# A change to a kernel

A Trainium2 kernel in raw Bass. Each change is traced through the code before it is run; then its result is given, and at the end why.

## The inputs

From the reference program:

~~~python
D_MODEL = 1024
BATCH = 1
SEQ = 256
DEPTH = 2
LRU_WIDTH = 512
LRU_BLOCKS = 8
LRU_BLOCK = LRU_WIDTH // LRU_BLOCKS
LRU_C = 8.0
CONV_WIDTH = 4
RWKV_HEADS = 8
RWKV_HEAD = 64
RWKV_WIDTH = RWKV_HEADS * RWKV_HEAD
W_LORA = 64
A_LORA = 64
G_LORA = 128
LN_X_EPS = 1e-5 * RWKV_HEAD
MLSTM_HEADS = 8
MLSTM_HEAD = 128
MLSTM_WIDTH = MLSTM_HEADS * MLSTM_HEAD
MLSTM_CHUNK = 128
D_FF = 2816
N_EXPERTS = 8
TOP_K = 2
EXPERT_BLOCK = 256
RMS_EPS = 1e-6
EVEN_IN = 2 * LRU_WIDTH + 3 * RWKV_WIDTH + W_LORA + A_LORA + G_LORA
ODD_IN = 2 * MLSTM_WIDTH + 2 * MLSTM_HEADS
kernel_name = 'hybrid_rglru_rwkv7_mlstm_moe'
~~~

The reference program's inputs, by name, type and shape:

~~~text
x: float32 [1, 256, 1024]
l0_norm_mix: float32 [1024]
l0_w_in: float32 [1024, 2816]
l0_conv_w: float32 [4, 512]
l0_conv_b: float32 [512]
l0_gate_a_w: float32 [8, 64, 64]
l0_gate_a_b: float32 [512]
l0_gate_x_w: float32 [8, 64, 64]
l0_gate_x_b: float32 [512]
l0_lru_lambda: float32 [512]
l0_shift_mu: float32 [1792]
l0_w0: float32 [512]
l0_w_up: float32 [64, 512]
l0_a0: float32 [512]
l0_a_up: float32 [64, 512]
l0_g_up: float32 [128, 512]
l0_k_k: float32 [512]
l0_k_a: float32 [512]
l0_r_k: float32 [8, 64]
l0_ln_x_w: float32 [512]
l0_ln_x_b: float32 [512]
l0_w_out: float32 [1024, 1024]
l0_norm_ffn: float32 [1024]
l0_ffn_w1: float32 [1024, 2816]
l0_ffn_w3: float32 [1024, 2816]
l0_ffn_w2: float32 [2816, 1024]
l1_norm_mix: float32 [1024]
l1_w_in: float32 [1024, 2064]
l1_conv_w: float32 [4, 1024]
l1_conv_b: float32 [1024]
l1_wq: float32 [8, 128, 128]
l1_wk: float32 [8, 128, 128]
l1_wv: float32 [8, 128, 128]
l1_ig_b: float32 [8]
l1_fg_b: float32 [8]
l1_mh_norm_w: float32 [1024]
l1_w_out: float32 [1024, 1024]
l1_norm_ffn: float32 [1024]
l1_router: float32 [1024, 8]
l1_moe_w1: float32 [8, 1024, 2816]
l1_moe_w3: float32 [8, 1024, 2816]
l1_moe_w2: float32 [8, 2816, 1024]
final_norm: float32 [1024]
~~~

## The kernel

This version passes the check below. Parts that the changes do not touch are left out, as marked.

~~~python
from contextlib import ExitStack
import numpy as np
import concourse.bass as bass
from concourse import mybir
ALU = mybir.AluOpType
ACT = mybir.ActivationFunctionType
AX = mybir.AxisListType
F32 = mybir.dt.float32
I32 = mybir.dt.int32
U32 = mybir.dt.uint32
U8 = mybir.dt.uint8
P = 128
T = 256
D = 1024
KD = D // P
CH = T // P
F = 2816
NF = F // P
RS = NF // 2
GROUPS = [(0, 4), (4, 8), (8, 11)]
E = 8
HD = 64
LV = 7
# ... lines 24 to 29 stand in the diff
                  ("l0_gate_x_b", 4), ("l0_lru_lambda", 4), ("l0_shift_mu", 14), ("l0_w0", 4),
                  ("l0_a0", 4), ("l0_k_k", 4), ("l0_k_a", 4), ("l0_r_k", 4), ("l0_ln_x_w", 4),
                  ("l0_ln_x_b", 4), ("l0_norm_ffn", 8), ("l1_norm_mix", 8), ("l1_conv_w", 32),
                  ("l1_conv_b", 8), ("l1_mh_norm_w", 8), ("l1_norm_ffn", 8), ("final_norm", 8)]:
    VECS[_name] = NV
    NV += _n
IDENT, BLK, ONES, MEAN_D, MEAN_H, BLKM, SU, IU, SL, IOTA, ROWS, EPS = [P * i for i in range(12)]
# ... lines 37 to 61 left out
def hybrid_rglru_rwkv7_mlstm_moe(nc, A, out):
    ctx = ExitStack()
    with ctx:
        def sb(name, shape, dt=F32):
            return ctx.enter_context(nc.sbuf_tensor(name, shape, dt))
        def sem(name):
            return ctx.enter_context(nc.semaphore(name))
        REG = RS * D
        W = sb("W", [P, 3 * REG])
        RA, RB, RC = 0, REG, 2 * REG
        x = sb("x", [P, KD, T])
        xn = sb("xn", [P, KD, T])
        SN = 12900
        S = sb("S", [P, SN])
# ... lines 76 to 80 left out
        ps = ctx.enter_context(nc.psum_tensor("ps", [P, 8, 512], F32))
        def view(buf, start, pattern, /, **dims):
            n = 1
            for v in dims.values():
                n *= v
            return buf[:, start:start + n].rearrange(pattern, **dims)
        def col(name, j):
            return vec[:, VECS[name] + j:VECS[name] + j + 1]
        def con(at, rows=slice(0, P), n=P):
            return cf[rows, at:at + n]
        WIN_BLOCKS = [(20, 2), (12, 4), (8, 4), (16, 4), (0, 4), (4, 4)]
        win = []
        at = RA
# ... lines 94 to 102 left out
        at = 0
        def take(n):
            nonlocal at
            at += n
            assert at <= SN
            return at - n
# ... lines 109 to 151 left out
        w1r = view(W, RA, "p (k n) -> p k n", k=KD, n=RS * P)
        w3r = view(W, RB, "p (k n) -> p k n", k=KD, n=RS * P)
        w2r = view(W, RC, "p (s n) -> p s n", s=RS, n=D)
# ... lines 155 to 166 left out
        at = 0
# ... lines 168 to 173 left out
        enm = view(S, take(512), "p (b t) -> p b t", b=2, t=T)
        CN = view(S, take(512), "p (b t) -> p b t", b=2, t=T)
        kw = view(S, take(256), "p (b t) -> p b t", b=2, t=P)
        qsc = view(S, take(256), "p (b t) -> p b t", b=2, t=P)
        den = view(S, take(512), "p (b t) -> p b t", b=2, t=T)
        wts = S[:, take(8):][:, 0:8]
        gtok = view(S, take(16), "p (c h) -> p c h", c=CH, h=8)
        at0 = take(10 * T)
# ... lines 182 to 207 stand in the diff
        sq_done, mean_done, root_done, xn_done = sem("sq_done"), sem("mean_done"), sem("root_done"), sem("xn_done")
        zeroed = sem("zeroed")
        proj, part, mixed, lgact = sem("proj"), sem("part"), sem("mixed"), sem("lgact")
        omm_done, lora_act, kk_sq, kk_sum, kk_root, kk_ready = [sem(n) for n in
            ("omm_done", "lora_act", "kk_sq", "kk_sum", "kk_root", "kk_ready")]
        z_done, sg_done, am_done, a_done, g_done, g_out, cum_done, e_done = [sem(n) for n in
            ("z_done", "sg_done", "am_done", "a_done", "g_done", "g_out", "cum_done", "e_done")]
        lam_exp, lam_in, sp4_done = sem("lam_exp"), sem("lam_in"), sem("sp4_done")
        conv0, lgate, lgate_out, lth, lth_in, lroot, y_lru = [sem(n) for n in
            ("conv0", "lgate", "lgate_out", "lth", "lth_in", "lroot", "y_lru")]
        ops_done, tr_done, tr_out, pair_done, pair_out, xt_init = [sem(n) for n in
            ("ops_done", "tr_done", "tr_out", "pair_done", "pair_out", "xt_init")]
        zmm, zcp, xmm, xcp = sem("zmm"), sem("zcp"), sem("xmm"), sem("xcp")
        nv_done, nv_out, u_done, u_out, st_done, st_out, y_done, y_out = [sem(n) for n in
            ("nv_done", "nv_out", "u_done", "u_out", "st_done", "st_out", "y_done", "y_out")]
        ln_mm, ln_c, ln_sq, ln_root, bonus_mm, y_rw = [sem(n) for n in
            ("ln_mm", "ln_c", "ln_sq", "ln_root", "bonus_mm", "y_rw")]
        wo_done, res_done = sem("wo_done"), sem("res_done")
        up_done, silu_done, hid_done, down_done = [sem(n) for n in ("up_done", "silu_done", "hid_done", "down_done")]
        gt_done, p1, rows_in, row_g, row_m, rows_done, gtr_done, gtok_out = [sem(n) for n in
            ("gt_done", "p1", "rows_in", "row_g", "row_m", "rows_done", "gtr_done", "gtok_out")]
        xm_out, z_out, conv1, xc_done, qkv_done, qk_out, kv_out = [sem(n) for n in
            ("xm_out", "z_out", "conv1", "xc_done", "qkv_done", "qk_out", "kv_out")]
        bc_done, kq_done, dlog_done, exp_done, masked, wts_done, enm_out, qsc_done, kw_done = [sem(n) for n in
            ("bc_done", "kq_done", "dlog_done", "exp_done", "masked", "wts_done", "enm_out", "qsc_done", "kw_done")]
        cn_done, cn_out, sT_done, nd_done, h_done, hsq_done, hm_done, hroot_done, y1_done = [sem(n) for n in
# ... lines 234 to 243 stand in the diff
        block = ctx.enter_context(nc.Block())
        PAIRS = []
        for b, (j0, n) in enumerate(WIN_BLOCKS):
            for i in range(0, n, 2):
                PAIRS.append((b, i * P, j0 + i))
# ... lines 249 to 252 left out
        def _(sp):
            sp.dma_start(x[:, :, :], A["xT"].rearrange("(k p) t -> p k t", p=P)).then_inc(in_x, 16)
            sp.dma_start(cf[:, :], A["cf"]).then_inc(in_con, 16)
            w = A["l0_w_in"].rearrange("(k p) n -> p k n", p=P)
            for b, (j0, n) in enumerate(WIN_BLOCKS):
                sp.dma_start(win[b], w[:, :, j0 * P:(j0 + n) * P]).then_inc(in_win[b], 16)
                if b == 1:
                    sp.dma_start(small0, A["small0"]).then_inc(in_small0, 16)
            sp.dma_start(wo0, A["l0_w_out"].rearrange("(k p) n -> p k n", p=P)).then_inc(in_wo0, 16)
            def ring(w1, w3, w2, h, wait13, wait2):
                for g, (s0, s1) in enumerate(GROUPS):
                    c0, c1 = (RS * h + s0) * P, (RS * h + s1) * P
                    wait13(g)
                    sp.dma_start(w1r[:, :, s0 * P:s1 * P], w1[:, :, c0:c1]).then_inc(in_w1[g], 16)
                    sp.dma_start(w3r[:, :, s0 * P:s1 * P], w3[:, :, c0:c1]).then_inc(in_w3[g], 16)
                    wait2(g)
                    sp.dma_start(w2r[:, s0:s1, :], w2[:, RS * h + s0:RS * h + s1, :]).then_inc(in_w2[g], 16)
# ... lines 270 to 272 left out
            sp.wait_ge(y_lru, 1)
            sp.wait_ge(y_rw, 2)
            ring(f1, f3, f2, 0, lambda g: None,
                 lambda g: sp.wait_ge(wo_done, 4) if g == 0 else None)
            ring(f1, f3, f2, 1, lambda g: sp.wait_ge(up_done, GROUPS[g][1]),
                 lambda g: sp.wait_ge(down_done, GROUPS[g][1]))
            w = A["l1_w_in"].rearrange("(k p) n -> p k n", p=P)
            sp.wait_ge(up_done, NF)
            sp.dma_start(wgt, A["wgt"].rearrange("p (k n) -> p k n", k=KD)).then_inc(in_xm, 16)
            sp.dma_start(sel, A["sel"].rearrange("p (h n) -> p h n", h=8)).then_inc(in_xm, 16)
            sp.dma_start(wxm, w[:, :, 0:D]).then_inc(in_xm, 16)
            sp.dma_start(wz, w[:, :, D:2 * D]).then_inc(in_z, 16)
# ... lines 285 to 332 stand in the diff
            sp.wait_ge(stored, 16 * KD)
        @block.gpsimd
        def _(pool):
            n = [0]
# ... lines 337 to 345 left out
            for q in range(4):
                ins = nc.gpsimd.tensor_copy(XT[:, q], con(IDENT).unsqueeze(1).broadcast_to([P, 4, P]))
                ins = nc.gpsimd.tensor_copy(X[:, q], con(IDENT).unsqueeze(1).broadcast_to([P, 4, P]))
                ins.then_inc(xt_init, 1)
            pool.wait_ge(res_done, 16)
            nc.gpsimd.memset(xmp[:, :, 0:3], 0.0).then_inc(zeroed, 1)
            for h in range(8):
                pool.wait_ge(exp_done, h + 1)
# ... lines 354 to 365 stand in the diff
                return nc.tensor.matmul(o, l, r, start=start, stop=stop, **kw)
            def norm_mean(i, bank):
                for k in range(KD):
                    pe.wait_ge(sq_done, KD * i + k + 1)
                    ins = mm(ps[:, bank, 0:T], con(MEAN_D), xn[:, k, :], k == 0, k == KD - 1)
# ... lines 371 to 373 left out
            def project(i):
                b, c0, j = PAIRS[i]
                if c0 == 0:
                    pe.wait_ge(in_win[b], 16)
# ... lines 378 to 392 left out
            pe.wait_ge(in_small0, 16)
# ... lines 394 to 450 left out
            for q in range(4):
# ... lines 452 to 458 left out
                bank, = claim(1)
# ... lines 460 to 478 left out
            for c in range(CH):
                if c == 1:
                    pe.wait_ge(st_out, 1)
                for hh in range(8):
                    q, j = 2 * c + hh % 2, hh // 2
                    bank = 0 if c == 0 or hh % 2 else 1
# ... lines 485 to 541 left out
            def up(f):
                h, s = divmod(f, RS)
                g = min(s // 4, 2)
                if s % 4 == 0:
                    pe.wait_ge(in_w1[g], 16 * (h + 1))
                    pe.wait_ge(in_w3[g], 16 * (h + 1))
                if f >= 4:
                    pe.wait_ge(hid_done, f - 3)
                for a, w in enumerate((w1r, w3r)):
                    for k in range(KD):
                        if f == 0 and a == 0:
                            pe.wait_ge(xn_done, KD + k + 1)
                        ins = mm(ps[:, 4 + f % 4, a * T:(a + 1) * T], w[:, k, s * P:(s + 1) * P], xn[:, k, :],
                                 k == 0, k == KD - 1)
                ins.then_inc(up_done, 1)
            def down(f):
                h, s = divmod(f, RS)
                if s % 4 == 0:
                    pe.wait_ge(in_w2[min(s // 4, 2)], 16 * (h + 1))
                pe.wait_ge(hid_done, f + 1)
                for d in range(KD):
                    ins = mm(ps[:, d // 2, (d % 2) * T:(d % 2 + 1) * T], w2r[:, s, d * P:(d + 1) * P], hid0[:, f % 4, :],
                             f == 0 and d % 2 == 0, f == NF - 1, skip_group_check=True)
                ins.then_inc(down_done, 1)
            up(0)
            up(1)
            pe.wait_ge(res_done, 8)
# ... lines 569 to 580 left out
            pe.wait_ge(res_done, 16)
            for i in range(8):
# ... lines 583 to 590 left out
                ins.then_inc(p1, 1)
# ... lines 592 to 631 left out
            for h in range(8):
# ... lines 633 to 638 left out
                mm(ps[:, b0 + 1, T + P:2 * T], kw[:, s, :], con(ONES), True, True).then_inc(cn_done, 1)
# ... lines 640 to 648 left out
                ins.then_inc(nd_done, 1)
            pe.wait_ge(h_done, 8)
            for i in range(4):
                pe.wait_ge(hsq_done, i + 1)
                mm(ps[:, i, :], con(MEAN_H), xc1[:, 2 * i:2 * i + 2, :].rearrange("p j t -> p (j t)"), True, True).then_inc(hm_done, 1)
            pe.wait_ge(hroot_done, 4)
            pe.wait_ge(in_wo1, 16)
            for i in range(4):
                pe.wait_ge(y1_done, 2 * i + 2)
# ... lines 658 to 666 left out
            for c in range(CH):
                for i in range(2):
                    for k in range(4):
                        ins = nc.tensor.transpose(ps[:, 2 * c + i, k * P:(k + 1) * P], xn[:, 4 * i + k, c * P:(c + 1) * P], con(IDENT))
                    ins.then_inc(tk_done, 1)
            pe.wait_ge(sel_done, 1)
            mm(ps[:, 5, 16:24], con(SU), rt[:, 12, :], True, True)
            mm(ps[:, 5, 24:32], con(ONES), rt[:, 12, :], True, False)
# ... lines 675 to 774 stand in the diff
        def _(act):
            n = [0]
            def step(ins):
                n[0] += 1
# ... lines 779 to 781 left out
            act.dma_start(vec[:, :], A["vecs"]).then_inc(in_con, 16)
            act.dma_start(lmf, A["lm"]).then_inc(in_late, 16)
            act.dma_start(gb[:, :], A["gb"]).then_inc(in_late, 16)
            def norm_squares(ready, each):
                for k in range(KD):
                    ready(k)
                    A_(xn[:, k, :], x[:, k, :], ACT.Square).then_inc(sq_done, 1)
            def norm_root(i, bank):
# ... lines 790 to 793 left out
                A_(rs[:, :], ps[:, bank, 0:T], ACT.Sqrt, bias=con(EPS, n=1)).then_inc(root_done, 1)
# ... lines 795 to 800 left out
            def shifted(i):
                act.wait_ge(proj, i + 1)
                act.wait_ge(omm_done, 1)
                for u in range(2):
                    m = MIXAT[PAIRS[i][2] + u]
                    A_(mix[:, m, :], ps[:, i % 4, u * T:(u + 1) * T], ACT.Copy, scale=OMM[:, m:m + 1]).then_inc(part, 1)
# ... lines 807 to 830 left out
            A_(gate_rw[:, :, :].rearrange("p j t -> p (j t)"), ps[:, 4:6, :].rearrange("p b n -> p (b n)"), ACT.Copy).then_inc(g_out, 1)
# ... lines 832 to 840 left out
            for i in (7, 8):
                act.wait_ge(proj, i + 1)
                for u in range(2):
                    A_(lxp[:, 2 * (i - 7) + u, 3:259], ps[:, i % 4, u * T:(u + 1) * T], ACT.Copy).then_inc(lgact, 1)
# ... lines 845 to 848 left out
            def tr_evac(dst, i):
                act.wait_ge(tr_done, i + 1)
                A_(dst[:, i % 2, :, :].rearrange("p j v -> p (j v)"), ps[:, 4 + i % 4, :], ACT.Copy).then_inc(tr_out, 1)
# ... lines 852 to 867 left out
            for lv in range(1, LV):
                for q in range(4):
                    act.wait_ge(zmm, 4 * (lv - 1) + q + 1)
                    A_(Z[:, q].rearrange("p j t -> p (j t)"), ps[:, q, :], ACT.Copy).then_inc(zcp, 1)
            for c in range(CH):
# ... lines 873 to 875 left out
                if c == 1:
                    pairs = ps[:, 1, :].rearrange("p (j u v) -> p j u v", j=4, u=2)
                    A_(RHS[:, c].rearrange("p (j u) v -> p j u v", u=2)[:, :, 0, :], pairs[:, :, 0, :], ACT.Copy)
                    odd = ps[:, 0, :].rearrange("p (j u v) -> p j u v", j=4, u=2)
                    A_(RHS[:, c].rearrange("p (j u) v -> p j u v", u=2)[:, :, 1, :], odd[:, :, 1, :], ACT.Copy).then_inc(nv_out, 1)
                else:
                    A_(RHS[:, c].rearrange("p h v -> p (h v)"), ps[:, c, :], ACT.Copy).then_inc(nv_out, 1)
                act.wait_ge(u_done, c + 1)
                A_(U[:, c].rearrange("p h v -> p (h v)"), ps[:, 2, :], ACT.Copy).then_inc(u_out, 1)
                act.wait_ge(y_done, c + 1)
                for par in range(2):
                    A_(y0[half(par), :, c, :], ps[half(par), 4 + 2 * par + c, :].rearrange("p (j t) -> p j t", j=4),
                       ACT.Copy).then_inc(y_out, 1)
# ... lines 889 to 891 left out
            A_(y0f[:, :, :].rearrange("p j t -> p (j t)"), ps[:, 4:6, :].rearrange("p b n -> p (b n)"), ACT.Sqrt,
               bias=con(EPS + 1, n=1)).then_inc(ln_root, 1)
            act.wait_ge(wo_done, 4)
            norm_squares(lambda k: act.wait_ge(res_done, k + 1), None)
            norm_root(1, 4)
            for f in range(NF):
# ... lines 898 to 900 left out
                A_(sil0[:, f % 4, :], ps[:, 4 + f % 4, 0:T], ACT.Silu).then_inc(silu_done, 1)
            norm_squares(lambda k: act.wait_ge(res_done, 8 + k + 1), None)
# ... lines 903 to 909 left out
            for i in range(4):
                act.wait_ge(p1, i + 1)
                A_(xmp[:, 2 * i:2 * i + 2, 3:259], ps[:, i, :].rearrange("p (u t) -> p u t", u=2), ACT.Copy).then_inc(xm_out, 1)
            for j in range(8):
                act.wait_ge(conv1, j + 1)
                A_(xc1[:, j, :], xc1[:, j, :], ACT.Silu, bias=col("l1_conv_b", j)).then_inc(xc_done, 1)
            for i in range(4):
                act.wait_ge(p1, i + 5)
                A_(zs[:, 2 * i:2 * i + 2, :], ps[:, i, :].rearrange("p (u t) -> p u t", u=2), ACT.Sigmoid).then_inc(z_out, 1)
            act.wait_ge(gtr_done, 1)
            A_(gtok[:, :, :], ps[:, 5, 0:16].rearrange("p (c h) -> p c h", c=CH), ACT.Copy).then_inc(gtok_out, 1)
# ... lines 921 to 923 left out
            for i in range(4):
# ... lines 925 to 927 left out
                A_(k1[:, 2 * i:2 * i + 2, :], ps[:, b0 + 1, :].rearrange("p (u t) -> p u t", u=2), ACT.Copy).then_inc(qk_out, 1)
            for h in range(8):
# ... lines 930 to 937 left out
                A_(enm[:, s, :], ps[:, b0, T:2 * T], ACT.Copy).then_inc(enm_out, 1)
                act.wait_ge(cn_done, h + 1)
                A_(CN[:, s, :], ps[:, b0 + 1, T:2 * T], ACT.Copy).then_inc(cn_out, 1)
# ... lines 941 to 943 left out
            A_(misc[:, 86:87], con(EPS, n=1), ACT.Sqrt)
            act.wait_ge(h_done, 8)
            for i in range(4):
                act.wait_ge(hm_done, i + 1)
                A_(q1[:, 2 * i:2 * i + 2, :], ps[:, i, :].rearrange("p (u t) -> p u t", u=2), ACT.Sqrt, bias=con(EPS, n=1)).then_inc(hroot_done, 1)
# ... lines 949 to 992 stand in the diff
            norm_root(4, 4)
        @block.vector
        def _(dve):
            V = nc.vector
# ... lines 997 to 1012 left out
            def normed(i, name, dst):
                dve.wait_ge(root_done, i + 1)
                step(V.reciprocal(rs[:, :], rs[:, :]))
                for k in range(KD):
                    V.scalar_tensor_tensor(dst[:, k, :], x[:, k, :], col(name, k), rs[:, :], ALU.mult, ALU.mult).then_inc(xn_done, 1)
            dve.wait_ge(in_con, 32)
            mu0 = VECS["l0_shift_mu"]
            V.tensor_scalar(OMM, vec[:, mu0:mu0 + 14], -1.0, 1.0, ALU.mult, ALU.add).then_inc(omm_done, 1)
# ... lines 1021 to 1028 left out
            def shift(i):
                dve.wait_ge(part, 2 * i + 2)
                for u in range(2):
                    m = MIXAT[PAIRS[i][2] + u]
                    V.scalar_tensor_tensor(mix[:, m, 1:T], ps[:, i % 4, u * T:(u + 1) * T - 1],
                                           vec[:, mu0 + m:mu0 + m + 1], mix[:, m, 1:T], ALU.mult, ALU.add).then_inc(mixed, 1)
# ... lines 1035 to 1053 left out
            V.tensor_tensor(DSC, DSC, Gp[:, :, 1, P // 2], ALU.add).then_inc(cum_done, 1)
# ... lines 1055 to 1087 left out
            for q in range(4):
# ... lines 1089 to 1105 left out
                V.tensor_tensor(M[:, q], src, con(SL).unsqueeze(1).broadcast_to([P, 4, P]), ALU.mult).then_inc(pair_out, 1)
# ... lines 1107 to 1146 left out
            for i in range(2):
# ... lines 1148 to 1154 left out
                V.tensor_tensor(xn[:, 4 + 2 * i:6 + 2 * i, :], y1f[:, j0, :], gate_rw[:, j0, :], ALU.mult).then_inc(y_rw, 1)
            def residual(k0, done, count):
                for d in range(4):
                    dve.wait_ge(done, count(d))
                    for u in range(2):
                        V.tensor_tensor(x[:, 2 * d + u, :], x[:, 2 * d + u, :], ps[:, d, u * T:(u + 1) * T], ALU.add).then_inc(res_done, 1)
# ... lines 1161 to 1193 left out
            def normalised(h):
                b0, s = 4 * (h % 2), h % 2
                dve.wait_ge(nd_done, h + 1)
# ... lines 1197 to 1226 left out
            for i in range(4):
# ... lines 1228 to 1232 left out
                for j in (2 * i, 2 * i + 1):
                    V.tensor_tensor(h1[:, j, :], h1[:, j, :], zs[:, j, :], ALU.mult).then_inc(y1_done, 1)
# ... lines 1235 to 1248 left out
            for c in range(CH):
# ... lines 1250 to 1252 left out
                step(V.scalar_tensor_tensor(rt[:, 12 + c, :], iota8, rt[:, 4 + c, 1:2], rt[:, 12 + c, :], ALU.is_equal, ALU.add))
            step(V.tensor_tensor(rt[:, 8:10, :], rt[:, 8:10, :], rt[:, 10:12, :], ALU.add), sel_done)
            dve.wait_ge(pos_done, 1)
            step(V.scalar_tensor_tensor(rt[:, 14:16, :], ps[:, 5, 16:32].rearrange("p (c e) -> p c e", c=CH), 1.0, rt[:, 12:14, :], ALU.add, ALU.mult))
            step(V.tensor_scalar(rt[:, 14:16, :], rt[:, 14:16, :], -1.0, None, ALU.add))
            step(V.reduce_max(rt[:, 6, 2:3], ps[:, 5, 32:40], AX.X))
            step(V.tensor_scalar(rt[:, 6, 3:4], rt[:, 6, 2:3], float(SLOTS), None, ALU.is_gt))
            V.tensor_copy(flag[0:1, 0:1], rt[0:1, 6, 3:4]).then_inc(flag_done, 1)
# ... lines 1261 to 1301 stand in the diff
    def a(name):
        return np.asarray(i[name])
    o = {}
    o["xT"] = np.ascontiguousarray(a("x")[0].T)
    vecs = np.zeros((P, NV), np.float32)
    for name, at in VECS.items():
        v = a(name).reshape(-1, P).T
# ... lines 1309 to 1315 left out
    small[0:HD, 2] = a("l0_w_up").reshape(HD, 4, P)
    small[HD:, 2] = a("l0_a_up").reshape(HD, 4, P)
    small[:, 3] = a("l0_g_up").reshape(P, 4, P)
    o["small0"] = small.reshape(P, 2048)
    o["wqkv"] = np.ascontiguousarray(np.stack([a("l1_wq"), a("l1_wk"), a("l1_wv")]).transpose(2, 0, 1, 3)).reshape(P, 3 * D)
# ... lines 1321 to 1329 stand in the diff
    import concourse.bacc as bacc
    from concourse.bass_utils import run_bass_kernel_spmd
    nc = bacc.Bacc("TRN2", target_bir_lowering=False, num_devices=1)
    arrays = {f"in_{k}": v for k, v in inputs_of(inputs).items()}
    A = {k[3:]: nc.dram_tensor(k, v.shape, mybir.dt.from_np(v.dtype), kind="ExternalInput").ap() for k, v in arrays.items()}
    out = nc.dram_tensor("out_T", (D, T), F32, kind="ExternalOutput").ap()
    hybrid_rglru_rwkv7_mlstm_moe(nc, A, out)
    r = run_bass_kernel_spmd(nc, [arrays], core_ids=[0])
    return np.ascontiguousarray(r.results[0]["out_T"].T).reshape(1, T, D)
~~~

## The check

Each version is built for the chip and then run in the instruction-level simulator with its race detector on. The run must end, and the outputs must be finite and agree with the reference within bounds. A version can fail by a data race, a semaphore race, a deadlock, NaN or inf, wrong values, a read of memory that it has not written, or a refusal by the build. The simulator fills memory that was never written with NaN and refuses most reads of bytes that still belong to an earlier tile. The race detector takes semaphore waits and drains, with what follows from them, as order. Queue order serves between TensorE's matmuls and transposes, except in the row-tile case below; on another engine it does not order a compute instruction's write after an earlier compute instruction's read, whatever the distance. It also counts as data races, when nothing orders them, two engines on one PSUM bank and 32-partition quadrant, reads included; two matmuls from different row tiles of one tiling mode into one bank and quadrant; and two Pool instructions in which different Q7 cores both read or both write the same 16 partitions, the cores being counted from each operand's start partition. A wait on an engine's compute instruction covers its earlier compute instructions. Most reads of SBUF or PSUM bytes last written under another tensor's name are refused, padding included.

## Change 1, to the kernel above

~~~diff
--- before.py
+++ after.py
@@ -24,6 +24,15 @@
 DECAY = float(np.exp(-0.5))
 SLOTS = 96
 PASSES = -(-T // SLOTS)
+HALF = F // 2
+QN = HALF // 4
+NB = QN // 32
+STAGES = 2 * E
+UNITS = STAGES * KD
+TILES = STAGES * NB
+USLOTS = 9
+DSLOTS = 7
+GATHERS = ((0, 2), (2, 5), (5, 8))
 VECS = {}
 NV = 0
 for _name, _n in [("l0_norm_mix", 8), ("l0_conv_w", 16), ("l0_conv_b", 4), ("l0_gate_a_b", 4),
@@ -182,26 +191,34 @@
         row = S[0:8, at0:at0 + 10 * T].rearrange("p (n t) -> p n t", n=10)
         h1 = xn
         at = 0
-        xtok = view(S, take(2048), "p (c n) -> p c n", c=CH, n=D)
-        OH = view(S, take(9 * T), "p (e c s) -> p e c s", e=9, c=CH, s=SLOTS)
-        SG = view(S, take(9 * T), "p (e t) -> p e t", e=9, t=T)
-        OHg = view(S, take(2 * T), "p (b c s) -> p b c s", b=2, c=CH, s=P)
-        xg = view(S, take(2 * KD * SLOTS), "p (b k s) -> p b k s", b=2, k=KD, s=SLOTS)
-        sil = view(S, take(2 * T), "p (b n) -> p b n", b=2, n=2 * SLOTS)
-        hid = view(S, take(4 * T), "p (b f s) -> p b f s", b=4, f=2, s=SLOTS)
-        ye = S[:, take(D):][:, 0:D]
-        at0 = take(8 * 16)
-        rt = S[:, at0:at0 + 128].rearrange("p (n e) -> p n e", n=16)
-        wrt = view(S, take(64), "p (k e) -> p k e", k=KD, e=E)
+        xg = view(S, take(E * KD * SLOTS), "p (e k s) -> p e k s", e=E, k=KD, s=SLOTS)
+        sil = view(S, take(2 * QN), "p (b n) -> p b n", b=2, n=QN)
+        hid = S[:, take(QN):][:, 0:QN]
+        at0 = take(2 * 3 * QN)
+        hidT = view(S, at0, "p (b t n) -> p b t n", b=2, t=3, n=QN)
+        OHg = view(S, at0, "p (e c s) -> p e c s", e=E, c=CH, s=P)
+        SG = view(S, take(E * T), "p (e t) -> p e t", e=E, t=T)
+        OH = view(S, take(CH * E * SLOTS), "p (c e s) -> p c e s", c=CH, e=E, s=SLOTS)
+        xtok = xn[:, :, :].rearrange("p (c k) t -> p c (k t)", c=CH)
+        UN = 2 * 4 * QN
+        w13 = [view(W, UN * i, "p (w q n) -> p w q n", w=2, q=4, n=QN) for i in range(USLOTS)]
+        at1 = UN * USLOTS
+        w2t = [W[:, at1 + D * i:at1 + D * (i + 1)] for i in range(DSLOTS)]
+        at1 += D * DSLOTS
+        ye = W[:, at1:at1 + D]
+        rt = W[:, at1 + D:at1 + D + 128].rearrange("p (n e) -> p n e", n=16)
+        wrt = view(W, at1 + D + 128, "p (k e) -> p k e", k=KD, e=E)
+        assert at1 + D + 192 <= 3 * REG
         gb = sb("gb", [8, 2])
         idx = sb("idx", [P, CH, 8], U32)
         flag = sb("flag", [1, 1], I32)
         in_x, in_con, in_late = sem("in_x"), sem("in_con"), sem("in_late")
-        in_win = [sem(f"in_win{i}") for i in range(6)]
-        in_small0, in_wo0 = sem("in_small0"), sem("in_wo0")
-        in_w1 = [sem(f"in_w1_{g}") for g in range(3)]
-        in_w3 = [sem(f"in_w3_{g}") for g in range(3)]
-        in_w2 = [sem(f"in_w2_{g}") for g in range(3)]
+        in_d = [sem(f"in_d{i}") for i in range(DSLOTS)]
+        in_win, in_small0 = in_d[0:6], in_d[6]
+        in_wo0 = sem("in_wo0")
+        in_u = [sem(f"in_u{i}") for i in range(USLOTS)]
+        in_w1, in_w3, in_w2 = in_u[0:3], in_u[3:6], in_u[6:9]
+        U_BASE, D_BASE = 2, 1
         in_xm, in_z, in_qkv, in_wo1, in_rt = sem("in_xm"), sem("in_z"), sem("in_qkv"), sem("in_wo1"), sem("in_rt")
         stored = sem("stored")
         dve_seq, act_seq, pool_seq = sem("dve_seq"), sem("act_seq"), sem("pool_seq")
@@ -234,10 +251,9 @@
             ("cn_done", "cn_out", "sT_done", "nd_done", "h_done", "hsq_done", "hm_done", "hroot_done", "y1_done")]
         lg_done, tk_done, tk_out, rt_exp_in, rt_exp, sel_done, pos_done, pos_out, slots_done, flag_done = [sem(n) for n in
             ("lg_done", "tk_done", "tk_out", "rt_exp_in", "rt_exp", "sel_done", "pos_done", "pos_out", "slots_done", "flag_done")]
-        oh_done, ohg_done, sgt_done, sg_out, moe_zero = [sem(n) for n in
-            ("oh_done", "ohg_done", "sgt_done", "sg_out", "moe_zero")]
-        m_up, m_silu, m_hid, m_down, m_yout, m_sc, m_add, m_gather, m_xg = [sem(n) for n in
-            ("m_up", "m_silu", "m_hid", "m_down", "m_yout", "m_sc", "m_add", "m_gather", "m_xg")]
+        oh_done, ohg_done, sgt_done, sg_out = [sem(n) for n in ("oh_done", "ohg_done", "sgt_done", "sg_out")]
+        m_u, m_silu, m_hid, m_ht, m_d, m_yout, m_sc, m_add, m_gather, m_xg = [sem(n) for n in
+            ("m_u", "m_silu", "m_hid", "m_ht", "m_d", "m_yout", "m_sc", "m_add", "m_gather", "m_xg")]
         lm_ready = sem("lm_ready")
         x_final, pos_shifted = sem("x_final"), sem("pos_shifted")
         SQ = {"mix0": 0, "ffn0": 1, "mix1": 2, "ffn1": 3, "final": 4}
@@ -285,48 +301,58 @@
             sp.wait_ge(down_done, NF)
             sp.dma_start(wqkv, A["wqkv"].rearrange("p (a h n) -> p a h n", a=3, h=8)).then_inc(in_qkv, 16)
             sp.dma_start(wo1, A["l1_w_out"].rearrange("(k p) n -> p k n", p=P)).then_inc(in_wo1, 16)
-            e1 = A["l1_moe_w1"].rearrange("e (k p) n -> e p k n", p=P)
-            e3 = A["l1_moe_w3"].rearrange("e (k p) n -> e p k n", p=P)
-            e2 = A["l1_moe_w2"].rearrange("e (s p) n -> e p s n", p=P)
-            sp.wait_ge(res_done, 24)
+            u13 = A["moe13"].rearrange("(u p) n -> u p n", p=P)
+            u2 = A["moe2"].rearrange("(u p) n -> u p n", p=P)
+            def load_u(n, u):
+                sp.dma_start(w13[(UNITS * n + u) % USLOTS], u13[u].rearrange("p (w q n) -> p w q n", w=2, q=4)).then_inc(in_u[(UNITS * n + u) % USLOTS], 16)
+            def load_d(n, v):
+                sp.dma_start(w2t[(TILES * n + v) % DSLOTS], u2[v]).then_inc(in_d[(TILES * n + v) % DSLOTS], 16)
+            def refill_up(n, g):
+                for k in range(KD):
+                    u = g * KD + k
+                    if u + USLOTS < UNITS:
+                        sp.wait_ge(m_u, UNITS * n + u + 1)
+                        load_u(n, u + USLOTS)
+            def refill_down(n, pair):
+                for v in (2 * pair + DSLOTS, 2 * pair + 1 + DSLOTS):
+                    if v < TILES:
+                        sp.wait_ge(m_d, NB * E * n + pair + 1)
+                        load_d(n, v)
+            def refills(n):
+                refill_up(n, 0)
+                for e in range(E):
+                    refill_up(n, 2 * e + 1)
+                    for p in range(5):
+                        refill_down(n, NB * e + p)
+                    if e < E - 1:
+                        refill_up(n, 2 * e + 2)
+                    for p in range(5, NB):
+                        refill_down(n, NB * e + p)
+            sp.wait_ge(p1, 8)
+            for i in (4, 5, 6, 7):
+                load_u(0, i)
+            sp.wait_ge(nd_done, 8)
+            for i in (1, 2, 3):
+                load_u(0, i)
+            sp.wait_ge(y1_done, 8)
+            load_u(0, 0)
+            sp.wait_ge(wo_done, 8)
+            load_u(0, 8)
             sp.dma_start(wrt, A["wrt"].rearrange("p (k e) -> p k e", k=KD)).then_inc(in_rt, 16)
-            def load13(g, e, h, w, dst, s):
-                s0, s1 = GROUPS[g]
-                sp.dma_start(dst[:, :, s0 * P:s1 * P], w[e, :, :, (RS * h + s0) * P:(RS * h + s1) * P]).then_inc(s[g], 16)
-            def load2(g, e, h):
-                s0, s1 = GROUPS[g]
-                sp.dma_start(w2r[:, s0:s1, :], e2[e, :, RS * h + s0:RS * h + s1, :]).then_inc(in_w2[g], 16)
-            def half0(e, ge, first):
-                for g in range(3):
-                    if not first:
-                        sp.wait_ge(m_up, ge * RS + (8, 10, 11)[g])
-                    load13(g, e, 0, e1, w1r, in_w1)
-                    load13(g, e, 0, e3, w3r, in_w3)
-                    if not first:
-                        sp.wait_ge(m_down, ge * RS + (8, 10, 11)[g])
-                    load2(g, e, 0)
-            def half1(e, ge):
-                for g in range(3):
-                    sp.wait_ge(m_up, ge * RS + RS + (2, 4, 6)[g])
-                    load13(g, e, 1, e1, w1r, in_w1)
-                    load13(g, e, 1, e3, w3r, in_w3)
-                    sp.wait_ge(m_down, ge * RS + RS + (2, 4, 6)[g])
-                    load2(g, e, 1)
-            sp.wait_ge(wo_done, 8)
-            half0(0, 0, True)
-            with sp.Fori(0, E - 1) as e:
-                half1(e, e)
-                half0(e + 1, e + 1, False)
-            half1(E - 1, E - 1)
+            for v in range(DSLOTS):
+                load_d(0, v)
+            refills(0)
             sp.wait_ge(flag_done, 1)
             over = sp.value_load(flag[0:1, 0:1], min_val=0, max_val=1)
             with sp.If(over != 0):
                 for n in range(1, PASSES):
-                    half0(0, E * n, False)
-                    with sp.Fori(0, E - 1) as e:
-                        half1(e, e + E * n)
-                        half0(e + 1, e + (E * n + 1), False)
-                    half1(E - 1, E * n + E - 1)
+                    sp.wait_ge(m_u, UNITS * n)
+                    for i in range(USLOTS):
+                        load_u(n, i)
+                    sp.wait_ge(m_d, NB * E * n)
+                    for v in range(DSLOTS):
+                        load_d(n, v)
+                    refills(n)
             for k in range(KD):
                 sp.wait_ge(xn_done, 4 * KD + k + 1)
                 sp.dma_start(out[k * P:(k + 1) * P, :], xn[:, k, :]).then_inc(stored, 16)
@@ -354,12 +380,6 @@
                 b = h % 2
                 nc.gpsimd.tensor_tensor(dmat[:, b, :].rearrange("p (c t) -> p c t", c=CH), dmat[:, b, :].rearrange("p (c t) -> p c t", c=CH),
                                         con(IU).unsqueeze(1).broadcast_to([P, CH, P]), ALU.mult).then_inc(masked, 1)
-            pool.wait_ge(res_done, 24)
-            nc.gpsimd.memset(OH[:, E, :, :], 0.0).then_inc(moe_zero, 1)
-            nc.gpsimd.memset(SG[:, 0, :], 0.0).then_inc(moe_zero, 1)
-            nc.gpsimd.memset(ye, 0.0).then_inc(m_yout, 1)
-            for s in (m_up, m_hid, m_down):
-                pool.sem_inc(s, RS)
         @block.tensor
         def _(pe):
             def mm(o, l, r, start, stop, **kw):
@@ -675,100 +695,111 @@
             mm(ps[:, 5, 24:32], con(SU), rt[:, 13, :], False, True)
             mm(ps[:, 5, 32:40], con(ONES), rt[:, 12, :], True, False)
             mm(ps[:, 5, 32:40], con(ONES), rt[:, 13, :], False, True).then_inc(pos_done, 1)
-            def gather_matrices(n):
-                for e in range(E):
-                    pe.wait_ge(ohg_done, E * n + e + 1)
-                    if e >= 2:
-                        pe.wait_ge(sg_out, E * n + e - 1)
+            def gather(n, i):
+                e0, e1 = GATHERS[i]
+                pe.wait_ge(oh_done, 2 * n + (1 if i == 0 else 2))
+                o, w = (e1 - e0) * SLOTS, KD * n * len(GATHERS)
+                for k in range(KD):
+                    if i == 0:
+                        bank, at = k // 2, (k % 2) * o
+                    else:
+                        bank, at = 6 + k % 2, 0
+                        if k >= 2:
+                            pe.wait_ge(m_xg, 20 * n + 4 + 8 * (i - 1) + k - 1)
+                        elif i == 2:
+                            pe.wait_ge(m_xg, 20 * n + 12)
+                        else:
+                            pe.wait_ge(sg_out, 4 * n + 3 + k)
                     for c in range(CH):
-                        ins = nc.tensor.transpose(ps[:, 6 + e % 2, c * P:(c + 1) * P], OHg[:, e % 2, c, :], con(IDENT))
+                        ins = mm(ps[:, bank, at:at + o], xtok[:, c, k * P:(k + 1) * P],
+                                 OH[:, c, e0:e1, :].rearrange("p e s -> p (e s)"), c == 0, c == 1)
+                    if i or k % 2:
+                        ins.then_inc(m_gather, 1)
+            def scatter_matrices(n):
+                pe.wait_ge(ohg_done, n + 1)
+                for i in range(4):
+                    if i >= 2:
+                        pe.wait_ge(sg_out, 4 * n + i - 1)
+                    for u in range(2):
+                        for c in range(CH):
+                            ins = nc.tensor.transpose(ps[:, 6 + i % 2, u * T + c * P:u * T + (c + 1) * P], OHg[:, 2 * i + u, c, :], con(IDENT))
                     ins.then_inc(sgt_done, 1)
-            def gather(e, gx):
-                pe.wait_ge(m_add, gx * 2)
-                for k in range(KD):
-                    for c in range(CH):
-                        ins = mm(ps[:, 2 + k // 4, (k % 4) * SLOTS:(k % 4 + 1) * SLOTS], xtok[:, c, k * P:(k + 1) * P],
-                                 OH[:, e, c, :], c == 0, c == 1)
-                ins.then_inc(m_gather, 1)
-            def scatter(e, ge, gx, r):
+            def scatter(n, e, r):
                 if r == 0:
-                    pe.wait_ge(m_yout, ge + 1)
-                    pe.wait_ge(m_xg, gx + 1)
-                else:
-                    pe.wait_ge(m_add, gx * 2 + 1)
+                    pe.wait_ge(m_yout, E * n + e + 1)
+                if e == E - 1:
+                    pe.wait_ge(m_add, 2 * (E * n + e))
+                pe.wait_ge(m_hid, 3 * (STAGES * n + min(2 * e + 3, STAGES - 1)) + 1 + r)
                 for d in range(4):
-                    ins = mm(ps[:, 2 + d // 2, (d % 2) * T:(d % 2 + 1) * T], ye[:, (4 * r + d) * P:(4 * r + d + 1) * P],
+                    ins = mm(ps[:, 2 * r + d // 2, (d % 2) * T:(d % 2 + 1) * T], ye[:, (4 * r + d) * P:(4 * r + d + 1) * P],
                              SG[:, e, :], True, True)
                 ins.then_inc(m_sc, 1)
-            def expert(e, ge, gx, b):
-                def landed(s, f):
-                    h, slot = divmod(f, RS)
-                    if slot % 4 == 0:
-                        pe.wait_ge(s[min(slot // 4, 2)], (ge * 2 + (h + 3)) * 16)
-                def up(p):
-                    pe.wait_ge(m_hid, ge * RS + p + 9)
-                    for u in range(2):
-                        f = 2 * p + u
-                        landed(in_w1, f)
-                        landed(in_w3, f)
-                    for a, w in enumerate((w1r, w3r)):
-                        for u in range(2):
-                            s0 = (2 * p + u) % RS * P
-                            o = a * T + u * SLOTS
-                            for k in range(KD):
-                                ins = mm(ps[:, 4 + p % 4, o:o + SLOTS], w[:, k, s0:s0 + P], xg[:, b, k, :], k == 0, k == KD - 1)
-                    ins.then_inc(m_up, 1)
-                def down(p):
-                    pe.wait_ge(m_hid, ge * RS + p + 12)
-                    for turn in range(3):
-                        if turn < 2:
-                            landed(in_w2, 2 * p + turn)
-                        for g in range(4):
-                            i, odd = divmod(g, 2)
-                            u, t = (odd, 1) if turn == 2 else (turn, 2 * odd)
-                            ins = mm(ps[32 * g:32 * g + 32, turn // 2, :], hid[:, p % 4, u, 32 * t:32 * t + 32],
-                                     w2r[:, (2 * p + u) % RS, 512 * i:512 * (i + 1)], p == 0 and turn != 1, p == RS - 1 and turn != 0,
-                                     skip_group_check=True)
-                    ins.then_inc(m_down, 1)
-                pe.wait_ge(m_xg, gx + 1)
-                up(0)
-                up(1)
-                for p in range(RS):
-                    if p + 2 < RS:
-                        up(p + 2)
-                    if p == 0:
-                        pe.wait_ge(m_yout, ge + 1)
-                    down(p)
-                    if p in (1, 3):
-                        scatter(e, ge, gx, p // 2)
-                    if p == 6:
-                        gather(e + 1, gx + 1)
+            def up(n, g):
+                e = g // 2
+                if n or g:
+                    pe.wait_ge(m_hid, 3 * (STAGES * n + g))
+                if g >= 4 and g % 2 == 0:
+                    pe.wait_ge(m_add, 2 * (E * n + e - 1))
+                if g in (0, 4, 10):
+                    pe.wait_ge(m_xg, 20 * n + {0: 4, 4: 12, 10: 20}[g])
+                for k in range(KD):
+                    u = UNITS * n + g * KD + k
+                    pe.wait_ge(in_u[u % USLOTS], 16 * (U_BASE + u // USLOTS + 1))
+                    for t in range(3):
+                        for w in range(2):
+                            for q in range(4):
+                                ins = mm(ps[32 * q:32 * q + 32, 2 * t + w, 0:QN], xg[:, e, k, 32 * t:32 * t + 32],
+                                         w13[u % USLOTS][:, w, q, :], k == 0, k == KD - 1)
+                    ins.then_inc(m_u, 1)
+            def down(n, e, p):
+                if p == 0:
+                    pe.wait_ge(m_ht, 3 * (STAGES * n + 2 * e + 1))
+                    pe.wait_ge(m_yout, E * n + e)
+                if p == 5:
+                    pe.wait_ge(m_ht, 3 * (STAGES * n + 2 * e + 2))
+                for turn in range(3):
+                    if turn < 2:
+                        v = TILES * n + 2 * NB * e + 2 * p + turn
+                        pe.wait_ge(in_d[v % DSLOTS], 16 * (D_BASE + v // DSLOTS + 1))
+                    for g in range(4):
+                        i, odd = divmod(g, 2)
+                        u, t = (odd, 1) if turn == 2 else (turn, 2 * odd)
+                        h, b = divmod(2 * p + u, NB)
+                        v = TILES * n + 2 * NB * e + 2 * p + u
+                        ins = mm(ps[32 * g:32 * g + 32, 6 + turn // 2, :], hidT[:, h, t, 32 * b:32 * b + 32],
+                                 w2t[v % DSLOTS][:, 512 * i:512 * (i + 1)], p == 0 and turn != 1, p == NB - 1 and turn != 0,
+                                 skip_group_check=True)
+                ins.then_inc(m_d, 1)
             def experts(n):
-                pe.wait_ge(sg_out, E * (n + 1))
-                with pe.Fori(0, E // 2) as i:
-                    for b in range(2):
-                        expert(i * 2 + b, i * 2 + (b + E * n), i * 2 + (b + (E + 1) * n), b)
+                gather(n, 0)
+                up(n, 0)
+                scatter_matrices(n)
+                gather(n, 1)
+                up(n, 1)
+                gather(n, 2)
+                pe.wait_ge(m_xg, 20 * n + 20)
+                for p in range(5):
+                    down(n, 0, p)
+                for e in range(E):
+                    if e < E - 1:
+                        up(n, 2 * e + 2)
+                    for p in range(5, NB):
+                        down(n, e, p)
+                    if e < E - 1:
+                        up(n, 2 * e + 3)
+                        for p in range(5):
+                            down(n, e + 1, p)
+                            if p in (1, 2):
+                                scatter(n, e, p - 1)
                 for r in range(2):
-                    scatter(E, E * (n + 1), (E + 1) * n + E, r)
+                    scatter(n, E - 1, r)
             pe.wait_ge(tk_out, 4)
-            gather_first = [(k, c) for k in range(KD) for c in range(CH)]
-            pe.wait_ge(oh_done, 1)
-            for k, c in gather_first:
-                ins = mm(ps[:, 2 + k // 4, (k % 4) * SLOTS:(k % 4 + 1) * SLOTS], xtok[:, c, k * P:(k + 1) * P], OH[:, 0, c, :], c == 0, c == 1)
-            ins.then_inc(m_gather, 1)
-            gather_matrices(0)
-            pe.wait_ge(moe_zero, 2)
             experts(0)
             pe.wait_ge(flag_done, 1)
             over = pe.value_load(flag[0:1, 0:1], min_val=0, max_val=1)
             with pe.If(over != 0):
                 for n in range(1, PASSES):
-                    pe.wait_ge(oh_done, n + 1)
-                    pe.wait_ge(m_add, (2 * E + 2) * n)
-                    for k, c in gather_first:
-                        ins = mm(ps[:, 2 + k // 4, (k % 4) * SLOTS:(k % 4 + 1) * SLOTS], xtok[:, c, k * P:(k + 1) * P], OH[:, 0, c, :], c == 0, c == 1)
-                    ins.then_inc(m_gather, 1)
-                    gather_matrices(n)
+                    pe.wait_ge(m_add, 2 * E * n)
                     experts(n)
             norm_mean(4, 4)
         @block.scalar
@@ -949,44 +980,59 @@
             act.wait_ge(wo_done, 8)
             norm_squares(lambda k: act.wait_ge(res_done, 16 + k + 1), None)
             norm_root(3, 4)
+            act.wait_ge(tk_done, 4)
             for u in range(4):
-                act.wait_ge(tk_done, u + 1)
                 A_(xtok[:, u // 2, (u % 2) * 512:(u % 2 + 1) * 512], ps[:, u, :], ACT.Copy).then_inc(tk_out, 1)
             act.wait_ge(rt_exp_in, 1)
             A_(rt[:, 6, 0:2], rt[:, 6, 0:2], ACT.Exp).then_inc(rt_exp, 1)
-            def gather_matrices(n):
-                for e in range(E):
-                    act.wait_ge(sgt_done, E * n + e + 1)
-                    A_(SG[:, e + 1, :], ps[:, 6 + e % 2, 0:T], ACT.Copy).then_inc(sg_out, 1)
-            def gathered(b, gx):
-                act.wait_ge(m_gather, gx + 1)
-                A_(xg[:, b, :, :].rearrange("p (a k) s -> p a (k s)", a=2), ps[:, 2:4, 0:4 * SLOTS], ACT.Copy).then_inc(m_xg, 1)
-            def expert(ge, gx, b):
-                for p in range(RS):
-                    act.wait_ge(m_up, ge * RS + p + 12)
-                    act.wait_ge(m_hid, ge * RS + p + 11)
-                    A_(sil[:, p % 2, :], ps[:, 4 + p % 4, 0:2 * SLOTS], ACT.Silu).then_inc(m_silu, 1)
-                    if p == 8:
-                        gathered(1 - b, gx + 1)
-                act.wait_ge(m_down, ge * RS + 22)
+            def gathered(n, i):
+                e0, e1 = GATHERS[i]
+                if i == 0:
+                    for b in range(4):
+                        act.wait_ge(m_gather, 20 * n + b + 1)
+                        A_(xg[:, e0:e1, 2 * b:2 * b + 2, :].rearrange("p e k s -> p k e s"),
+                           ps[:, b, 0:2 * (e1 - e0) * SLOTS].rearrange("p (k e s) -> p k e s", k=2, e=e1 - e0), ACT.Copy).then_inc(m_xg, 1)
+                else:
+                    for k in range(KD):
+                        act.wait_ge(m_gather, 20 * n + 4 + 8 * (i - 1) + k + 1)
+                        A_(xg[:, e0:e1, k, :], ps[:, 6 + k % 2, 0:(e1 - e0) * SLOTS].rearrange("p (e s) -> p e s", e=e1 - e0), ACT.Copy).then_inc(m_xg, 1)
+            def scatter_matrices(n):
+                for i in range(4):
+                    act.wait_ge(sgt_done, 4 * n + i + 1)
+                    A_(SG[:, 2 * i:2 * i + 2, :].rearrange("p e t -> p (e t)"), ps[:, 6 + i % 2, :], ACT.Copy).then_inc(sg_out, 1)
+            def gate(n, g):
+                act.wait_ge(m_u, KD * (STAGES * n + g + 1))
+                for t in range(3):
+                    i = 3 * (STAGES * n + g) + t
+                    if i >= 2:
+                        act.wait_ge(m_hid, i - 1)
+                    A_(sil[:, i % 2, :], ps[:, 2 * t, 0:QN], ACT.Silu).then_inc(m_silu, 1)
+            def expert_out(n, e):
+                act.wait_ge(m_d, NB * (E * n + e + 1))
+                if n or e:
+                    act.wait_ge(m_sc, 2 * (E * n + e))
                 for i in range(2):
                     for b2 in range(2):
-                        ins = A_(ye[64 * b2:64 * b2 + 64, 512 * i:512 * (i + 1)], ps[64 * i:64 * i + 64, b2, :], ACT.Copy)
+                        ins = A_(ye[64 * b2:64 * b2 + 64, 512 * i:512 * (i + 1)], ps[64 * i:64 * i + 64, 6 + b2, :], ACT.Copy)
                 ins.then_inc(m_yout, 1)
             def experts(n):
-                with act.Fori(0, E // 2) as i:
-                    for b in range(2):
-                        expert(i * 2 + (b + E * n), i * 2 + (b + (E + 1) * n), b)
-            act.wait_ge(m_yout, 1)
-            gathered(0, 0)
-            gather_matrices(0)
+                gathered(n, 0)
+                gate(n, 0)
+                scatter_matrices(n)
+                gathered(n, 1)
+                gate(n, 1)
+                gathered(n, 2)
+                for e in range(E):
+                    if e < E - 1:
+                        gate(n, 2 * e + 2)
+                    expert_out(n, e)
+                    if e < E - 1:
+                        gate(n, 2 * e + 3)
             experts(0)
             act.wait_ge(flag_done, 1)
             over = act.value_load(flag[0:1, 0:1], min_val=0, max_val=1)
             with act.If(over != 0):
                 for turn in range(1, PASSES):
-                    gathered(0, (E + 1) * turn)
-                    gather_matrices(turn)
                     experts(turn)
             act.wait_ge(x_final, 1)
             norm_squares(lambda k: None, None)
@@ -1261,41 +1307,51 @@
             def gather_matrices(n):
                 for e in range(E):
                     for c in range(CH):
-                        ins = V.tensor_scalar(OH[:, e, c, :], con(IOTA, n=SLOTS), rt[:, 14 + c, e:e + 1], None, ALU.is_equal)
-                    if e == 0:
+                        ins = V.tensor_scalar(OH[:, c, e, :], con(IOTA, n=SLOTS), rt[:, 14 + c, e:e + 1], None, ALU.is_equal)
+                    if e in (1, E - 1):
                         ins.then_inc(oh_done, 1)
-                    if E * n + e >= 2:
-                        dve.wait_ge(sgt_done, E * n + e - 1)
+                for e in range(E):
                     for c in range(CH):
-                        ins = V.tensor_scalar(OHg[:, e % 2, c, :], con(ROWS), rt[:, 14 + c, e:e + 1], rt[:, 8 + c, e:e + 1], ALU.is_equal, ALU.mult)
-                    ins.then_inc(ohg_done, 1)
-            def add(gx, r):
-                dve.wait_ge(m_sc, gx * 2 + (r + 1))
+                        ins = V.tensor_scalar(OHg[:, e, c, :], con(ROWS), rt[:, 14 + c, e:e + 1], rt[:, 8 + c, e:e + 1], ALU.is_equal, ALU.mult)
+                ins.then_inc(ohg_done, 1)
+            def add(n, e, r):
+                dve.wait_ge(m_sc, 2 * (E * n + e) + r + 1)
                 V.tensor_tensor(x[:, 4 * r:4 * r + 4, :].rearrange("p d t -> p (d t)"), x[:, 4 * r:4 * r + 4, :].rearrange("p d t -> p (d t)"),
-                                ps[:, 2:4, :].rearrange("p b n -> p (b n)"), ALU.add).then_inc(m_add, 1)
-            def expert(ge, gx):
-                for p in range(RS):
-                    dve.wait_ge(m_silu, ge * RS + p + 1)
-                    dve.wait_ge(m_down, ge * RS + p + 9)
-                    V.tensor_tensor(hid[:, p % 4, :, :].rearrange("p f s -> p (f s)"), sil[:, p % 2, :], ps[:, 4 + p % 4, T:T + 2 * SLOTS], ALU.mult).then_inc(m_hid, 1)
-                    if p in (3, 5):
-                        add(gx, (p - 3) // 2)
+                                ps[:, 2 * r:2 * r + 2, :].rearrange("p b n -> p (b n)"), ALU.add).then_inc(m_add, 1)
+            def hidden(n, g):
+                e, h = divmod(g, 2)
+                for t in range(3):
+                    i = 3 * (STAGES * n + g) + t
+                    dve.wait_ge(m_silu, i + 1)
+                    if i:
+                        dve.wait_ge(m_ht, i)
+                    V.tensor_tensor(hid, sil[:, i % 2, :], ps[:, 2 * t + 1, 0:QN], ALU.mult).then_inc(m_hid, 1)
+                    dve.wait_ge(m_hid, i + 1)
+                    if t == 0:
+                        if g == 0:
+                            dve.wait_ge(sgt_done, 4 * (n + 1))
+                        if g >= 2:
+                            dve.wait_ge(m_d, NB * (E * n + e - 1) + (NB if h else 6))
+                    V.transpose(hidT[:, h, t, :], hid).then_inc(m_ht, 1)
             def experts(n):
-                with dve.Fori(0, E // 2) as i:
-                    for b in range(2):
-                        expert(i * 2 + (b + E * n), i * 2 + (b + (E + 1) * n))
-                for r in range(2):
-                    add((E + 1) * n + E, r)
+                hidden(n, 0)
+                hidden(n, 1)
+                for e in range(E):
+                    if e < E - 1:
+                        hidden(n, 2 * e + 2)
+                        hidden(n, 2 * e + 3)
+                    for r in range(2):
+                        add(n, e, r)
             gather_matrices(0)
             experts(0)
-            dve.wait_ge(m_add, 2 * E + 2)
+            dve.wait_ge(m_add, 2 * E)
             over = dve.value_load(flag[0:1, 0:1], min_val=0, max_val=1)
             with dve.If(over != 0):
                 for turn in range(1, PASSES):
                     step(V.tensor_scalar(rt[:, 14:16, :], rt[:, 14:16, :], -float(SLOTS), None, ALU.add), pos_shifted)
                     gather_matrices(turn)
                     experts(turn)
-                    dve.wait_ge(m_add, (2 * E + 2) * (turn + 1))
+                    dve.wait_ge(m_add, 2 * E * (turn + 1))
             V.memset(misc[:, 90:91], 0.0).then_inc(x_final, 1)
             normed(4, "final_norm", xn)
 def inputs_of(i):
@@ -1321,9 +1377,12 @@
     o["wgt"] = np.ascontiguousarray(a("l1_w_in")[:, 2 * D:].reshape(KD, P, 16).transpose(1, 0, 2)).reshape(P, KD * 16)
     o["wrt"] = np.ascontiguousarray(a("l1_router").reshape(KD, P, E).transpose(1, 0, 2)).reshape(P, KD * E)
     o["gb"] = np.ascontiguousarray(np.stack([a("l1_ig_b"), a("l1_fg_b")], 1))
-    for name in ("l0_w_in", "l0_w_out", "l0_ffn_w1", "l0_ffn_w3", "l0_ffn_w2", "l1_w_in", "l1_w_out",
-                 "l1_moe_w1", "l1_moe_w3", "l1_moe_w2"):
+    for name in ("l0_w_in", "l0_w_out", "l0_ffn_w1", "l0_ffn_w3", "l0_ffn_w2", "l1_w_in", "l1_w_out"):
         o[name] = np.ascontiguousarray(a(name))
+    w13 = np.stack([a(name).reshape(E, KD, P, 4, 2, QN).transpose(0, 4, 1, 2, 3, 5) for name in ("l1_moe_w1", "l1_moe_w3")], 4)
+    o["moe13"] = np.ascontiguousarray(w13).reshape(UNITS * P, 8 * QN)
+    w2 = a("l1_moe_w2").reshape(E, 4, 2, NB, 32, D).transpose(0, 2, 3, 1, 4, 5)
+    o["moe2"] = np.ascontiguousarray(w2).reshape(TILES * P, D)
     o["cf"], o["lm"], o["sel"] = constants()
     return o
 def kernel(**inputs):
~~~

### Trace

1. The diff in order.
 - Constants: QN=352, NB=11, UNITS=128, TILES=176, 9 up slots, 7 down slots.
 - Layout: `xtok` moves into `xn`; `ye`, `rt`, `wrt` and the weight slots move into `W`; `OHg` overlays `hidT`.
 - Semaphores: `in_u` and `in_d` alias the layer-0 load semaphores; `moe_zero` goes; `m_u`, `m_ht`, `m_d` come.
 - SP: early loads, then unrolled refills.
 - Pool: the zeroing and priming block goes.
 - PE, ACT, DVE: gather, up, down, scatter, gate, transpose and add are rewritten on banks 0-7.
 - Host: `moe13` and `moe2` replace the three MoE arrays.

2. Space. `S`: 6144+704+352+2112+2048+1536 = 12896 against 12900, so `take` passes. `OHg` needs 8·2·128 = 2048, within 2112. `W`: 9·2816=25344, +7168=32512, +1024+192=33728 against 33792. The assert holds. The fixed tensors are unchanged.

3. Do the host layouts match the indices? F splits as q·704+h·352+n. `transpose(0, 4, 1, 2, 3, 5)` gives E,h,k,P,q,n, and stacking at axis 4 inserts w. Unit (2e+h)·8+k is `g * KD + k`. For `moe2` the order E,h,b,q,32,D gives tile 22e+11h+b. `up` writes partition 32q+s (slot 32t+s). `V.transpose(hidT[:, h, t, :], hid)`, in 32x32 blocks as the Trainium skill describes for VectorE, gives partition 32q+j, column 32b+s: F row q·704+h·352+32b+j, exactly the row of tile (h,b). They match.

4. Down output. Bank 6 gets t=0 and t=2 from both u; bank 7 gets t=1, with u split by quadrant. Starts fall at p=0, turns 0 and 2; turn 1 adds. `ye` rows are then t0, t2, and two partial copies of t1, as in the previous version with its `ROWS`. The four copies fill all of `ye` before the first scatter, so the removed memset leaves no unwritten byte.

5. Semaphore bases. Each `in_w*` took two loads (32), and `U_BASE` is 2; `in_win` and `in_small0` took one (16), and `D_BASE` is 1. Unit 0 waits for 48, unit 9 for 64. In pass 1 unit 128 uses slot 2, with 128//9=14, so 16·17; slot 2 had units 2,11,...,119, which is 14, and the 15th makes 17 with the base. Each refill waits for the consuming `m_u` or `m_d`, so one slot has one DMA in flight.

6. Can SP's order starve PE? SP: refill_up 0, 1, downs 0-4, refill_up 2, downs 5-10, refill_up 3. PE: up 0, up 1, downs 0-4, up 2, downs 5-10, up 3. Down 3 needs tile 7, loaded after `m_d`≥1; down 8 needs tile 17, loaded at pair 5. up(2) needs units 16-23, loaded by refills 0 and 1. At e=7, u+9 passes 128 and nothing is asked for. No cycle.

7. The start of a pass. DVE's first transpose waits `sgt_done` 4, while up(1) needs `m_hid` 3: a cycle? PE issues scatter_matrices before up(1). Its third group needs `sg_out` 1, which ACT gives after gate(0). Gate i=2 needs `m_hid` 1, incremented before DVE's wait. The chain moves. That wait also protects `OHg` beneath `hidT`.

8. Gather. Round 0 fills banks 0-3 after `tk_out` 4, two 192-column groups per bank, the first finished before the second starts. `m_gather` gets 4+8+8=20 per pass, and `m_xg` likewise. Round 1, k=0 and 1 wait `sg_out` 3 and 4; k=2 waits `m_xg` 5, which is k=0's evacuation. Round 2 starts at 12. Experts 2-4 begin at g=4 (12), experts 5-7 at g=10 (20). `oh_done` comes at e=1 and e=7, giving 1 and 2.

9. Banks 0-5. up(g) waits `m_hid` 3g, so ACT and DVE have both read stage g-1. Scatter(e, r) writes banks 2r, 2r+1 and waits for hid t=r of stage 2e+3, the last reader. up(4) waits `m_add` 2, the adds of expert 0. The final scatter waits `m_add` 14. ACT reads even banks and DVE odd ones, so those never meet. Bank 5's router values are read by DVE before `oh_done`, which PE waits for before up(0).

10. Banks 6-7 and `ye`. down(e,0) waits `m_yout` e, the copy-out of e-1; expert_out(e) waits `m_d` 11(e+1) and `m_sc` 2e. In PE's order up(2e+2), downs 5-10, up(2e+3), downs 0-4 with scatters, each wait points backwards.

11. `hid`, `hidT`, `sil`. The product waits `m_ht` i; the transpose waits `m_hid` i+1; `sil` i waits `m_hid` i-1. At g=2e+2, `hidT[:, 0]` waits `m_d` 11e+6: down 5 reads block 10 of half 0, so six is right. At g=2e+3 it waits for all eleven. These explicit waits close the DVE hazards that queue order would not.

12. Does `xtok` over `xn` destroy live data? ACT now waits `tk_done` 4 before its first copy, and router matmuls that read `xn` earlier on PE are covered by it. Final squares overwrite `xn` after `x_final`, which follows all adds and so all gathers.

13. Early loads into `W`: slots 4-7 are exactly RB (11264-22528) after `p1` 8; slots 1-3 after `nd_done` 8; slot 0 after `y1_done` 8; the rest after `wo_done` 8. `wqkv` and `wo1` total 3072+8192=11264, the size of RC. Where `sel`, `zs` and the values lie is in left-out lines. No printed line contradicts the staggered waits.

14. `up` opens groups in four quadrants of a bank across k without `skip_group_check`. By the Trainium skill, clears go per bank and quadrant, and each pair holds a single group, so the sums are right. How the group check counts is not shown.

15. Later passes: every engine reaches pass n after `m_add` 16n or what follows from it; counts use 20n, 48n, 88n, 128n consistently.

16. No fault was found. The riskiest access is the early DMA into RB, closed as far as printed by `sp.wait_ge(p1, 8)`; next is scatter over banks 0-3 during gating, closed by its `m_hid` wait. The forecast is a pass, with a race in the hidden `W` layout as the main doubt.

Verdict before the run: it passes the check (chance of passing: 77 in 100).

### Result

The version passed the check. It also gave the right result on a Trainium2 chip.

## Why change 1 passed

A near version failed with a data race:

~~~text
PsumBankConflict: PSUM bank conflict (core 0): PE WRITE(ps) and the earlier Activation READ(ps) both use PSUM bank 1, partitions 0-31, and nothing orders them: the earlier instruction is Activation instruction #252 and engine PE is only synchronized with Activation instructions through #251.
Prior Instruction I-18368 : ACT Activation wait:S[m_gather]>=2 out=[dt.float32@S_set+192:[[12900, 128], [96, 2], [768, 2], [1, 96]]] in=[dt.float32@ps_set+512:[[4096, 128], [1, 384]], 0, 1, 0] func=ActivationFunctionType.Copy  update:S[m_xg]++1
[cut]
~~~

From that version to this one:

~~~diff
--- before.py
+++ after.py
@@ -321,8 +321,11 @@
             def refills(n):
                 refill_up(n, 0)
-                for g in range(1, STAGES):
-                    refill_up(n, g)
-                    e, h = divmod(g - 1, 2)
-                    for p in range(5) if h == 0 else range(5, NB):
+                for e in range(E):
+                    refill_up(n, 2 * e + 1)
+                    for p in range(5):
+                        refill_down(n, NB * e + p)
+                    if e < E - 1:
+                        refill_up(n, 2 * e + 2)
+                    for p in range(5, NB):
                         refill_down(n, NB * e + p)
             sp.wait_ge(p1, 8)
@@ -706,4 +709,6 @@
                         elif i == 2:
                             pe.wait_ge(m_xg, 20 * n + 12)
+                        else:
+                            pe.wait_ge(sg_out, 4 * n + 3 + k)
                     for c in range(CH):
                         ins = mm(ps[:, bank, at:at + o], xtok[:, c, k * P:(k + 1) * P],
@@ -723,4 +728,6 @@
                 if r == 0:
                     pe.wait_ge(m_yout, E * n + e + 1)
+                if e == E - 1:
+                    pe.wait_ge(m_add, 2 * (E * n + e))
                 pe.wait_ge(m_hid, 3 * (STAGES * n + min(2 * e + 3, STAGES - 1)) + 1 + r)
                 for d in range(4):
@@ -734,9 +741,7 @@
                 if g >= 4 and g % 2 == 0:
                     pe.wait_ge(m_add, 2 * (E * n + e - 1))
-                if g in (4, 10):
-                    pe.wait_ge(m_xg, 20 * n + (12 if g == 4 else 20))
+                if g in (0, 4, 10):
+                    pe.wait_ge(m_xg, 20 * n + {0: 4, 4: 12, 10: 20}[g])
                 for k in range(KD):
-                    if g == 0 and k % 2 == 0:
-                        pe.wait_ge(m_xg, 20 * n + k // 2 + 1)
                     u = UNITS * n + g * KD + k
                     pe.wait_ge(in_u[u % USLOTS], 16 * (U_BASE + u // USLOTS + 1))
~~~

The place is the first `up` stage. Round 0 of the gather leaves its sums in banks 0-3, and ACT empties them one bank per `m_xg` increment, four per pass. For each `k`, `up` writes `ps[32 * q:32 * q + 32, 2 * t + w, 0:QN]`, which is banks 0-5, already at k=0. So all four evacuations must finish first. The line is `pe.wait_ge(m_xg, 20 * n + {0: 4, 4: 12, 10: 20}[g])`, ahead of the k loop. At n=0, g=0 the `m_hid` wait is skipped by `if n or g`, so this one guards alone.

The near version waited `20 * n + k // 2 + 1` inside the loop: `m_xg` 1 at k=0. The message fits: PE was synchronized through Activation #251, while nothing ordered its write after #252, the copy waiting `m_gather` 2, which reads bank 1. The PE write to bank 1, partitions 0-31, is likely t=0, w=1, q=0. The old wait paced the reading of `xg` by k but not the banks written.

The rule comes from the PSUM page and the message: two engines on one bank and 32-partition quadrant, reads included, must be ordered; the page says the chip does not arbitrate. The near version on a chip: not run.

The trace in hindsight. The forecast was right, but no step closed the conflict the near version met. Step 8 recounts round 0 soundly, yet names the `m_xg` waits for g=4 and g=10 and omits the 4 for g=0.

Step 9, "up(g) waits `m_hid` 3g", holds, but at n=0, g=0 that count is zero and `if n or g` skips the wait, so it does not cover ACT's reads of the gather's banks. Step 9, "ACT reads even banks and DVE odd ones": `gathered(n, 0)` reads banks 0-3, and `add` reads banks 2r and 2r+1.

Step 15, "every engine reaches pass n after `m_add` 16n": SP starts that pass's loads after `m_u` 128n and `m_d` 88n.

Steps 12 and 13 rested partly on left-out lines, step 4 on unseen `ROWS` values. The pass settles the `W` layout doubt and step 14's group check for the simulator.

To carry over. When matmuls reuse PSUM banks that another engine is still emptying bank by bank, list every bank the first loop trip writes and check that the wait before it covers the evacuation of all of them, not just the operand slice that trip reads.
